# A change to a kernel

A Trainium2 kernel in raw Bass. Each change is traced through the code before it is run; then its result is given, and at the end why.

## The inputs

From the reference program:

~~~python
D_MODEL = 1024
BATCH = 1
SEQ = 256
DEPTH = 2
CTX_LEN = 256
GRID_W = 64
MIX_WIDTH = D_MODEL
A_WIDTH = MIX_WIDTH // 2
A_GROUPS = 4
A_GROUP_CH = A_WIDTH // A_GROUPS
A_CHUNK = 128
NA_HEADS = 8
NA_HEAD_DIM = (MIX_WIDTH - A_WIDTH) // NA_HEADS
NA_WIDTH = NA_HEADS * NA_HEAD_DIM
NA_WIN_ROWS = 8
NA_WIN_COLS = 16
O_NA_Q = 2 * A_WIDTH
O_NA_K = O_NA_Q + NA_WIDTH
O_NA_V = O_NA_K + NA_WIDTH
AB_IN_WIDTH = O_NA_V + NA_WIDTH
FN_WIDTH = MIX_WIDTH // 2
FN_GROUPS = 4
FN_GROUP_CH = FN_WIDTH // FN_GROUPS
GLA_HEADS = 4
GLA_VAL_WIDTH = MIX_WIDTH - FN_WIDTH
GLA_KEY_WIDTH = GLA_VAL_WIDTH // 2
GLA_DK = GLA_KEY_WIDTH // GLA_HEADS
GLA_DV = GLA_VAL_WIDTH // GLA_HEADS
GLA_LOW_RANK = 16
GLA_GATE_TEMP = 16.0
GLA_CHUNK = 64
O_Q = FN_WIDTH
O_K = O_Q + GLA_KEY_WIDTH
O_V = O_K + GLA_KEY_WIDTH
O_G = O_V + GLA_VAL_WIDTH
O_A = O_G + GLA_VAL_WIDTH
CD_IN_WIDTH = O_A + 2 * GLA_LOW_RANK
FFN_HIDDEN = -(-8 * D_MODEL // (3 * 256)) * 256
ROPE_BASE = 10000.0
RMS_EPS = 1e-6
def setup_inputs(seed=0):
    out = dict(first_inputs(seed))
    for name, value in second_inputs(seed + 1).items():
        if name != "x":
            out[name + "_2"] = value
    return out
def setup_inputs(seed=0):
    import zlib
    import numpy as np
    out = dict(_drawn_inputs(seed))
    spreads = {}
    factors = {'ab_sgu_norm_w': 4.17,
     'ab_sgu_b': 4.471,
     'ab_rel_bias': 4.228,
     'cd_decay_b_fwd': 5.575,
     'cd_decay_b_bwd': 6.329,
     'cd_head_norm_w': 4.107,
     'ev_ckv_gain_2': 6.802,
     'ev_sinks_2': 52.553,
     'od_pe_k_2': 37.632,
     'od_pe_v_2': 4.453}
    for name, (base, spread) in spreads.items():
        noise = np.random.default_rng([zlib.crc32(name.encode()), seed]).standard_normal(out[name].shape)
        drawn = base * np.exp(spread * noise) if base else spread * noise
        out[name] = jnp.asarray(drawn.astype(out[name].dtype))
    for name, factor in factors.items():
        out[name] = (out[name] * factor).astype(out[name].dtype)
    return out
~~~

## The kernel

This version passes the check below. Parts that the changes do not touch are left out, as marked.

~~~python
from contextlib import ExitStack
import itertools
import math
import numpy as np
import concourse.bass as bass
from concourse import mybir
F32 = mybir.dt.float32
U32 = mybir.dt.uint32
F32R = mybir.dt.float32r
BF16 = mybir.dt.bfloat16
ALU = mybir.AluOpType
ACT = mybir.ActivationFunctionType
AX_X = mybir.AxisListType.X
P = 128
D = 1024
DC = D // P
SEQ = 256
CTX = 256
TT = SEQ + CTX
FFN = 2816
FC = FFN // P
# ... lines 22 to 24 left out
LARGE = 3e38
# ... lines 26 to 28 left out
TILES = 16
SLOT = TILES * P
RING = 6
BANKS = 8
# ... lines 33 to 53 left out
SLOTS_ADA = 16 * DC // TILES
# ... lines 55 to 63 left out
SLOTS_FFN = FC * 3 * DC // TILES
SLOTS_MOE = EXPERTS * (FE // P) * 3 * DC // TILES
SLOTS_EXPERT = SLOTS_MOE // EXPERTS
FFN_AT = [SLOTS_ADA + 10 + 4]
# ... lines 68 to 74 left out
    def up(self, name, n=1):
        self.count[name] = self.count.get(name, 0) + n
        v = self.count[name]
        return v + self.i * self.per[name] if self.i is not None and name in self.per else v
    def enter(self, i, per):
        self.i, self.per, self.before = i, per, dict(self.count)
# ... lines 81 to 86 left out
def build(nc, stream, ada_stream, c_rows, small, x_t, ctx_t, mem_t, ab_bias, sgu, t5_bias, band_bias, cmp_bias, out):
    with ExitStack() as ctx:
        def sb(name, cols, dt=F32):
            return ctx.enter_context(nc.sbuf_tensor(name, [P, cols], dt))
        sems = {}
        def sem(name):
            if name not in sems:
                sems[name] = ctx.enter_context(nc.semaphore(name))
            return sems[name]
        with ExitStack() as plain:
            ring, hs, arena = (plain.enter_context(nc.sbuf_tensor(name, [P, cols], F32)) for name, cols in (
# ... lines 98 to 100 left out
        ring_part, hs_part = sb("ring_part", RING * SLOT, F32R), sb("h_part", DC * TT, F32R)
# ... lines 102 to 113 left out
        filler = sb("filler", SEQ, BF16)
        PS = [ctx.enter_context(nc.psum_tensor(f"bank{i}", [P, 512], F32)) for i in range(BANKS)]
        xv = xs[:, :].rearrange("p (c t) -> p c t", c=DC)
        hv = hs[:, :].rearrange("p (c t) -> p c t", c=DC)
        h_part = hs_part[:, :].rearrange("p (c t) -> p c t", c=DC)
        modv = mod[:, :].rearrange("p (l n s) -> p l n s", l=2, n=48)
        scalev = mod_scale[:, :].rearrange("p (l m c s) -> p l m c s", l=2, m=2, c=DC)
        def small_at(name, pattern=None, **dims):
            a, w = COL[name]
            v = consts[:, a:a + w]
            return v.rearrange(pattern, **dims) if pattern else v
        ident, ones = small_at("ident"), small_at("ones")
        neg_sinks = neg_sink[:, :].rearrange("p (g i) -> p g i", g=2)
        def area(at, cols, pattern=None, **dims):
            assert at + cols <= ARENA, (at, cols)
            v = arena[:, at:at + cols]
            return v.rearrange(pattern, **dims) if pattern else v
        def part_area(at, cols, pattern=None, **dims):
            v = arena_part[:, at:at + cols]
            return v.rearrange(pattern, **dims) if pattern else v
# ... lines 134 to 140 left out
        cmpv = area(CMPB, 512, "p (q h n) -> p q h n", q=2, h=16)
# ... lines 142 to 148 stand in the diff
        ada_row = area(4096, 2048)
# ... lines 150 to 177 left out
        slot_high = [part_area(13312 + SLOT * i, SLOT) for i in range(2)]
        next_high = part_area(10240, DC * SEQ, "p (c t) -> p c t", c=DC)
        cd_high = part_area(6144, DC * TT, "p (c t) -> p c t", c=DC)
        lowrank_high, lowrank_low = (part_area(12288 + 256 * i, 256, "p (c n) -> p c n", c=DC) for i in range(2))
        def next_slot_high(j, slots, at=8192):
            first = FFN_AT[j] + SLOTS_FFN
            highs = {first + 1 + i: slot_high[(first + i) % 2] for i in range(slots - 1)}
            return highs | {first: part_area(at, SLOT)}
# ... lines 186 to 194 stand in the diff
        g_silu = area(2560, 1024, "p (h t) -> p h t", h=4)
# ... lines 196 to 198 left out
        states = area(8192, 2048, "p (d c n e) -> p d c n e", d=2, c=2, n=4)
        qe = area(10240, 1024, "p (d c t) -> p d c t", d=2, c=2)
# ... lines 201 to 228 left out
        q_oT = area(0, 2048, "p (c t) -> p c t", c=8)
        kcT, vcT, ksT, kwT = (area(2048 + 256 * i, 256) for i in range(4))
# ... lines 231 to 240 stand in the diff
                      hv[:, 4:8, SEQ:TT].rearrange("p (t j) e -> p t j e", t=2)]
        x_tok_high = part_area(0, 2048, "p (t e) -> p t e", t=2)
        x_tok_low = part_area(2048, 2048, "p (t e) -> p t e", t=2)
# ... lines 244 to 275 left out
        X2 = slice(0, SEQ)
# ... lines 277 to 283 left out
        def full(b):
            return sem(f"bank_full{b}")
        def free(b):
            return sem(f"bank_free{b}")
# ... lines 288 to 301 left out
            def next_bank(self):
                b = self.round % BANKS
                self.round += 1
                return self.fill(b)
# ... lines 306 to 322 left out
            def emptied(self):
                return self._nth(self.turn - 1)
            def filled(self):
                return self._nth(self.turn - 1) + 1
            def freed(self, turn):
                return free(self._turn(turn)[0]), self._nth(turn) + 1
            def all_freed(self, first, n):
                return [self.freed(t) for t in range(max(first, first + n - BANKS), first + n)]
# ... lines 331 to 378 left out
        def products(book, w, n_out, rhs, cols, kc=DC, ready=None, after=None):
# ... lines 380 to 406 left out
        def token_steps(book, w, lhs, tiles, n=2, cols=512):
# ... lines 408 to 420 left out
        def keep_busy(book, n, cols=SEQ):
# ... lines 422 to 437 left out
        def sum_pe(book, name, at, cols, chunks=DC):
# ... lines 439 to 456 left out
        def rstd_pe(book, cols, busy=0):
# ... lines 458 to 460 left out
        def root_act(book, cols, eps_at, n=D):
# ... lines 462 to 477 left out
        def squares_act(book, cols, ready, sq=None):
# ... lines 479 to 513 left out
        def residual_dve(book, l, m, sides, between=None):
# ... lines 515 to 575 left out
        def norm_act(book, n, highs=None, sq=None, before=None):
# ... lines 577 to 613 left out
                        .then_inc(sem("ln_ready"), 1)
# ... lines 615 to 623 left out
                        .then_inc(sem("ln_ready"), 1)
            return shift_stream
        def norm_dve(book, n, evict, ahead, add, between=None, highs=None):
# ... lines 627 to 641 left out
                ahead(c, guess).then_inc(sem("begun"), 1)
# ... lines 643 to 654 left out
            book.eng.wait_ge(sem("begun"), begun)
# ... lines 656 to 707 left out
        def ln_pe(book, ready, at=X2):
# ... lines 709 to 721 left out
        def ln_act(book, n, at=X2):
# ... lines 723 to 741 left out
        def ln_residual_dve(book, between=None):
# ... lines 743 to 754 left out
        def split_slot(book, n, i, used=None, per=RING, highs=None, cols=SLOT):
            if used is not None:
                book.eng.wait_ge(sem("slots_used"), used if i is None else used + i * per)
            landed = 16 * (n // RING + 1)
            book.eng.wait_ge(sem(f"slot_landed{n % RING}"), landed if i is None else landed + i * (16 * per // RING))
            at = slice(n % RING * SLOT, n % RING * SLOT + cols)
            high = (highs[n] if highs else slot_high[n % 2])[:, 0:cols]
            round_dve(book, high, ring[:, at])
            low_dve(ring_part[:, at], ring[:, at], high).then_inc(sem("slot_split"), 1)
        def slot_high_act(book, n, highs, fresh=False, used=None):
            if not fresh:
                book.eng.wait_ge(sem("slots_used"), n if used is None else used)
            book.eng.wait_ge(sem(f"slot_landed{n % RING}"), 16 * (n // RING + 1))
            nc.scalar.activation(highs[n], ring[:, n % RING * SLOT:(n % RING + 1) * SLOT], ACT.Copy)\
                .then_inc(sem("slot_rounded"), 1)
        def slot_low_dve(book, n, highs):
            at = slice(n % RING * SLOT, (n % RING + 1) * SLOT)
            book.eng.wait_ge(sem("slot_rounded"), book.up("slot_rounded"))
            low_dve(ring_part[:, at], ring[:, at], highs[n]).then_inc(sem("slot_split"), 1)
        def next_slots_act(book, j, highs, back=DC + 1):
# ... lines 775 to 787 left out
        def half_low_dve(book, n, highs, part):
            cols = SLOT // 2
            if part == 0:
                book.eng.wait_ge(sem("slot_rounded"), book.up("slot_rounded"))
            at = slice(n % RING * SLOT + part * cols, n % RING * SLOT + (part + 1) * cols)
            ins = low_dve(ring_part[:, at], ring[:, at], highs[n][:, part * cols:(part + 1) * cols])
            if part:
                ins.then_inc(sem("slot_split"), 1)
        def mixed_act(book, high):
# ... lines 797 to 806 stand in the diff
                    split_slot(book, n + 3, None, used=n + 3, highs=highs)
            return between
        def rms_split_act(book, l, m, sides, ready, sq=None):
# ... lines 810 to 820 left out
        def rms_split_dve(book, l, m, sides, high=None, spread=None):
# ... lines 822 to 841 left out
        def ln_act_split(book, n, high=None):
# ... lines 843 to 846 left out
            nc.scalar.activation(mean[:, :], PS[b][:, 0:SEQ // 4], ACT.Identity, scale=1.0 / D).then_inc(free(b), 1)
# ... lines 848 to 866 left out
                        .then_inc(sem("ln_ready"), 1)
            return shift_stream
        def ln_dve(book, n, split=False, at=X2, high=None, gap=None):
# ... lines 870 to 895 left out
        def split_product(book, w, out_ap, high, low, start, stop, tile=None, highs=None):
            first = w.t % TILES == 0 if tile is None else tile == 0
            if first:
                book.eng.wait_ge(sem("slot_split"), book.up("slot_split"))
# ... lines 900 to 908 left out
        def split_products(book, w, n_out, high, low, cols, highs, ready="in_split", after=None):
            pair = []
            for n in range(2):
                pair.append(book.next_bank())
                book.eng.wait_ge(free(pair[-1]), book.emptied())
            for k in range(DC):
                book.eng.wait_ge(sem(ready), book.up(ready))
                for n, b in enumerate(pair):
                    m = split_product(book, w, PS[b][:, 0:cols], high[:, k, 0:cols], low[:, k, 0:cols],
                                      k == 0, k == DC - 1, tile=n * DC + k, highs=highs)
                    if k == DC - 1:
                        m.then_inc(full(b), 1)
            w.t += TILES
            if after:
                for n in range(2):
                    after(n, book.turn - 2 + n)
            more_split_products(book, w, n_out - 2, high, low, cols, highs, after)
        def more_split_products(book, w, n_out, high, low, cols, highs, after=None):
            for n in range(n_out):
                b = book.next_bank()
                book.eng.wait_ge(free(b), book.emptied())
                for k in range(DC):
                    m = split_product(book, w, PS[b][:, 0:cols], high[:, k, 0:cols], low[:, k, 0:cols],
                                      k == 0, k == DC - 1, highs=highs)
                m.then_inc(full(b), 1)
                if after:
                    after(n + 2, book.turn - 1)
        def split_token_products(book, w, high, low, tiles, highs, n=2, cols=512):
# ... lines 937 to 944 left out
                    book.eng.wait_ge(sem("slot_split"), book.up("slot_split"))
# ... lines 946 to 958 left out
        def ffn_block_pe(book, w, low, cols, nf, first_use=False, after=None):
# ... lines 960 to 1005 left out
        def ffn_block_act(book, cols, nf, down_turns=DC):
# ... lines 1007 to 1014 left out
        def ffn_block_dve(book, cols, nf, n, i, ahead, between=None, final=None, chunks=DC):
# ... lines 1016 to 1046 left out
        def ffn_pe(book, w, low, cols, after=None):
# ... lines 1048 to 1056 left out
        def ffn_act(book, cols, before_rest=None, rest_turns=DC):
# ... lines 1058 to 1064 left out
        def ffn_begin_dve(book, j, cols, more=None, clear=True, at=(1, 4)):
# ... lines 1066 to 1073 left out
        def ffn_dve(book, j, cols, keep, final=None, in_loop=None, in_rest=None):
# ... lines 1075 to 1094 left out
        def score_bank(n):
            return n % 4
# ... lines 1097 to 1100 left out
        def score_at(n, cols, skip=0):
            at = AT + STEP // 2 * (n % 6) + skip
            return area(at, cols)
# ... lines 1104 to 1145 left out
        def attention_act(book, steps):
            for what, a in order(len(steps)):
# ... lines 1148 to 1180 left out
                elif st["outs"]:
                    b = book.fill(out_bank(a))
                    book.eng.wait_ge(full(b), book.filled())
                    if st["late"]:
                        for dst, out, factor in st["outs"]:
                            nc.scalar.activation(dst, factor, ACT.Copy).then_inc(sem("out_factor"), 1)
# ... lines 1187 to 1190 left out
        def attention_dve(book, steps):
# ... lines 1192 to 1199 left out
                book.eng.wait_ge(sem("dve_step"), book.up("dve_step"))
            def scale(a):
# ... lines 1202 to 1211 left out
                    nc.vector.tensor_reduce(total, segs, AX_X, ALU.add).then_inc(sem("dve_step"), 1)
# ... lines 1213 to 1216 left out
                nc.vector.reciprocal(r, total).then_inc(sem("dve_step"), 1)
                step_done()
                if st["gate"] is not None:
                    gate = st["gate"]
                    rg = r if len(gate.shape) == 2 else r.rearrange("p (u n) -> p u n", u=gate.shape[1])
                    nc.vector.tensor_tensor(rg, rg, gate, ALU.mult).then_inc(sem("dve_step"), 1)
# ... lines 1223 to 1226 left out
            for what, a in order(len(steps)):
                st = steps[a]
# ... lines 1229 to 1235 stand in the diff
                    taken = []
                    for u, unit in enumerate(units):
                        b = book.fill(score_bank(unit["n"]))
# ... lines 1239 to 1262 left out
                            ins.then_inc(sem("dve_step"), 1)
                            step_done()
                            nc.vector.tensor_scalar(least, least, st["scale"], None, ALU.mult)\
# ... lines 1266 to 1276 left out
                            ins.then_inc(sem("dve_step"), 1)
# ... lines 1278 to 1304 left out
        def step(a, units, n, seg, scale, outs, extra=0, gate=None, mask=None, sink=None, joint=False, keep=None,
                 halves=True, copy_dve=False, late=None):
            whole_seg = score_at(units[0]["n"], n * (seg + extra)).rearrange("p (n k) -> p n k", n=n)
            sink_at = whole_seg[:, :, seg:seg + 1] if sink is not None else None
            used = whole_seg[:, :, 0:seg + 1] if sink is not None else whole_seg[:, :, 0:seg]
            direct = units[0]["direct"] is not None
            return dict(units=units, n=n, segs=used, scale=scale, outs=outs, gate=gate, mask=mask,
                        sink=sink, sink_at=sink_at, joint=joint, keep=keep, halves=halves, copy_dve=copy_dve, late=late,
                        direct=direct, fused=not (direct or joint or mask is not None))
        def unit(n, scores, turns, values, fills=(), direct=None):
            return dict(n=n, scores=scores, turns=turns, values=values, fills=fills, direct=direct)
        def segments(buf, n):
            return buf.rearrange("p (n k) -> p n k", n=n)
        def columns(buf, n):
            return [buf[:, P * j:P * (j + 1)] for j in range(n)]
        def bank_at(b, n, k):
            return PS[b][:, 0:n * k].rearrange("p (n k) -> p n k", n=n)
        def half(h):
            return slice(64 * h, 64 * h + 64)
# ... lines 1324 to 1383 left out
        def band_steps():
            steps = []
            for t, first in ((1, 0), (1, 2), (0, 0)):
# ... lines 1387 to 1389 left out
                for g in range(2):
                    n = 2 * a + g
                    b, r = score_bank(n), half(g)
                    buf = segments(score_at(2 * a, heads * (seg + 1), g * heads * (seg + 1)), heads)
                    units.append(unit(
# ... lines 1395 to 1399 left out
                        fills=[(buf[:, i, 0:seg], bank_at(b, heads, seg)[:, i, :],
# ... lines 1401 to 1408 left out
        def cross_steps(layer):
            xk, xvv = mem_keys[layer], mem_values[layer]
            steps = []
            for h in range(4):
                b, o = score_bank(h), out_bank(h)
                one = unit(
# ... lines 1415 to 1419 left out
                steps.append(step(h, [one], 2, SEQ, 128 ** -0.5, [(hv[:, h, X2], PS[o][:, X2])], copy_dve=True))
            return steps
# ... lines 1422 to 1440 stand in the diff
                    a, units = len(steps), []
                    o, nk = out_bank(a), P * (t + 1)
                    for g in range(2):
# ... lines 1444 to 1446 left out
                        buf = segments(flat, 2 * heads)
                        values, fills = [], []
                        for i in range(heads):
# ... lines 1450 to 1456 stand in the diff
                                       for m in range(2) for k in range(t + 1)]
                            fills += [(buf[:, 2 * i + m, :], bank_at(b, 2 * heads, nk)[:, 2 * i + m, :],
# ... lines 1459 to 1463 left out
                    gate = gates[:, t, :].rearrange("p (g i n) -> p g i n", g=2, n=3)[:, :, i0:i0 + heads, 1:3]
                    gate = gate.rearrange("p g i n -> p g (i n)") if heads == 1 else gate
# ... lines 1466 to 1468 left out
        marks = {}
        @block.tensor
        def _(pe):
# ... lines 1472 to 1488 left out
# ... lines 1489 to 1494 stand in the diff
# ... lines 1495 to 1522 left out
            for n in range(TILES):
                columns, rows = PS[b][:, 2 * n:2 * n + 2], ada_row[0:2, n * P:(n + 1) * P]
# ... lines 1525 to 1655 left out
            values = mem_value_products()
# ... lines 1657 to 1666 left out
            for h in range(4):
# ... lines 1668 to 1672 left out
                                             attT[:, d, h, t, :], start=d == 0, stop=d == 1)
# ... lines 1674 to 1688 stand in the diff
                turns.append((b, bk.emptied()))
            (sums, sums_free), *spreads = turns[:3]
            begun = turns[3:]
            tiles = [w.tiles(TILES)[0] for _ in range(2)]
# ... lines 1693 to 1745 left out
            def small_token_products(name, n):
                b = bk.next_bank()
                pe.wait_ge(free(b), bk.emptied())
                sw = small_at(name, "p (c n) -> p c n", c=DC)
                for t in range(2):
                    for k in range(DC):
                        m = nc.tensor.matmul(PS[b][:, t * n:(t + 1) * n], xv[:, k, t * P:(t + 1) * P], sw[:, k, :],
                                             start=k == 0, stop=k == DC - 1)
                m.then_inc(full(b), 1)
# ... lines 1755 to 1798 left out
            def cross(n):
                keep_busy(bk, 1)
                products(bk, w, 4, x_x, SEQ, ready=lambda k: pe.wait_ge(sem("ln_ready"), bk.up("ln_ready")))
# ... lines 1802 to 1806 left out
            bk.up("ln_ready", 8)
            keep_busy(bk, 2)
# ... lines 1809 to 1818 stand in the diff
                b = bk.next_bank()
                pe.wait_ge(free(b), bk.emptied())
                for q in range(32):
                    s, jj, r = q // TILES, q % TILES, 32 * (q % 4)
                    m = nc.tensor.matmul(PS[b][r:r + 32, 0:P], blk[:, kv, q, :], parts[s][:, jj * P:(jj + 1) * P],
                                         start=q < 4, stop=q >= 28)
# ... lines 1825 to 1837 stand in the diff
            for g in range(2):
                m = nc.tensor.matmul(PS[b][half(g), 0:15], small_at("w2_k"), hid[0][:, g, 0:15], start=True, stop=True)
# ... lines 1840 to 1842 left out
            for j in range(4):
                for g in range(2):
# ... lines 1845 to 1850 stand in the diff
            normed(lambda after: split_products(bk, w, DC, od_mixed, h_part, SEQ, od_out_high, ready="mixed_split",
# ... lines 1852 to 1854 left out
            pair = []
            for t in range(2):
# ... lines 1857 to 1863 stand in the diff
                                         start=k == 0, stop=k == DC - 1)
                    if k == DC - 1:
                        m.then_inc(full(b), 1)
            for t in range(2):
                for hc in range(2):
                    b = bk.next_bank()
                    pe.wait_ge(free(b), bk.emptied())
                    for c in range(4):
# ... lines 1872 to 1877 stand in the diff
            nc.tensor.matmul(PS[b][:, 0:8], small_at("earlier"), e_one[:, 0, :], start=True, stop=True)
            nc.tensor.matmul(PS[b][:, 8:16], ones, e_one[:, 0, :], start=True, stop=False)
# ... lines 1880 to 1885 stand in the diff
# ... lines 1886 to 2030 left out
        def _(act):
            bk = Book(act)
            def to(dst, func=ACT.Copy, rows=slice(0, P), cols=TT, scale=1.0):
                b = bk.next_bank()
                act.wait_ge(full(b), bk.filled())
                nc.scalar.activation(dst, PS[b][rows, 0:cols], func, scale=scale).then_inc(free(b), 1)
# ... lines 2037 to 2195 left out
            for c in range(DC):
# ... lines 2197 to 2200 left out
                nc.scalar.activation(next_high[:, c, :], xv[:, c, X2], ACT.Copy).then_inc(sem("in_high"), 1)
# ... lines 2202 to 2229 left out
            def split_high(n, i=None):
# ... lines 2231 to 2234 left out
                nc.scalar.activation(high, ring[:, where], ACT.Copy).then_inc(sem("moe_high"), 1)
# ... lines 2236 to 2243 left out
            bk.up("in_split", 6 * DC)
# ... lines 2245 to 2259 stand in the diff
            cross(4)
# ... lines 2261 to 2267 left out
            def gathered():
                for n, b in enumerate(GATHER_BANKS):
                    bk.fill(b)
                    act.wait_ge(full(b), bk.filled())
                    dst = (x_e_high if n < 4 else x_e_low)[:, 2 * (n % 4):2 * (n % 4) + 2, :]
# ... lines 2273 to 2287 left out
            with nc.scalar.Fori(0, times) as i:
# ... lines 2289 to 2302 left out
                def down_high(e, n):
                    b = bk.fill(4 + n)
                    act.wait_ge(full(b), bk.filled())
                    nc.scalar.activation(acc_high[:, n * 512:(n + 1) * 512], PS[b][:, :], ACT.Copy,
                                         scale=slot_gate[:, e:e + 1]).then_inc(sem("acc_high"), 1)
# ... lines 2308 to 2332 left out
        def _(dve):
            bk = Book(dve)
            def to(dst, rows=slice(0, P), cols=TT):
                b = bk.next_bank()
                dve.wait_ge(full(b), bk.filled())
                nc.vector.tensor_copy(dst, PS[b][rows, 0:cols]).then_inc(free(b), 1)
# ... lines 2339 to 2347 left out
                nc.vector.tensor_tensor(values, values, biases, ALU.add).then_inc(sem("dve_step"), 1)
                dve.wait_ge(sem("dve_step"), bk.up("dve_step"))
# ... lines 2350 to 2390 left out
            nc.vector.reciprocal(stats[:, 20:24], stats[:, 20:24]).then_inc(sem("dve_step"), 1)
            dve.wait_ge(sem("dve_step"), bk.up("dve_step"))
# ... lines 2393 to 2533 left out
                    nc.vector.scalar_tensor_tensor(z, z, 0.0, soft[:, d, c, :], ALU.min, ALU.subtract).then_inc(sem("dve_step"), 1)
                    dve.wait_ge(sem("dve_step"), bk.up("dve_step"))
# ... lines 2536 to 2555 left out
                dve.wait_ge(sem("dve_step"), bk.up("dve_step"))
                nc.vector.tensor_tensor(x, x, rope_tmp[:, c, :], ALU.add).then_inc(sem("dve_step"), 1)
                dve.wait_ge(sem("dve_step"), bk.up("dve_step"))
# ... lines 2559 to 2604 left out
                                ins.then_inc(sem("dve_step"), 1)
                                dve.wait_ge(sem("dve_step"), bk.up("dve_step"))
# ... lines 2607 to 2623 left out
                        ins.then_inc(sem("dve_step"), 1)
                        dve.wait_ge(sem("dve_step"), bk.up("dve_step"))
# ... lines 2626 to 2689 left out
                    nc.vector.max(top8[:, t, :], src).then_inc(sem("dve_step"), 1)
                    dve.wait_ge(sem("dve_step"), bk.up("dve_step"))
                    nc.vector.match_replace(wk, top8[:, t, :], src, -3e38).then_inc(sem("dve_step"), 1)
                    dve.wait_ge(sem("dve_step"), bk.up("dve_step"))
                nc.vector.tensor_tensor(wk, wk, s, ALU.is_equal).then_inc(sem("dve_step"), 1)
                dve.wait_ge(sem("dve_step"), bk.up("dve_step"))
                nc.vector.tensor_scalar(wk, wk, NEG, None, ALU.mult).then_inc(sem("dve_step"), 1)
# ... lines 2697 to 2707 left out
            between = mixed_low_dve(bk, ev_mixed, EV_OUT, ev_out_high)
# ... lines 2709 to 2717 left out
            def keep_x(c):
                if c == 0:
                    dve.wait_ge(sem("ln_ready"), 2 * DC)
# ... lines 2721 to 2724 left out
            def level_x(c, guess):
                return nc.vector.tensor_tensor(xv[:, c, X2], xv[:, c, X2], PS[guess][:, X2], ALU.subtract)
# ... lines 2727 to 2750 stand in the diff
                    win = bass.AP(part.tensor, part.offset, [list(part.ap[0]), [1, 32], [16, 15]])
                    emb = small_at(pe_name)[half(g), :].rearrange("p (q z) -> p q z", z=1)
# ... lines 2753 to 2781 stand in the diff
                where, high = moe_slot(n)
                low_dve(ring_part[:, where], ring[:, where], high).then_inc(sem("moe_split"), 1)
# ... lines 2784 to 2812 left out
            def x_low(n):
                b = bk.order[x_first + n][0]
                dve.wait_ge(sem("x_tok_high"), bk.up("x_tok_high"))
                t, cols = n // 2, slice(n % 2 * 512, (n % 2 + 1) * 512)
                nc.vector.tensor_tensor(x_tok_low[:, t, cols], PS[b][:, :], x_tok_high[:, t, cols].bitcast(F32),
                                        ALU.subtract).then_inc(free(b), 1)
# ... lines 2819 to 2834 left out
            x_low(1)
            dve.wait_ge(sem("chosen"), bk.up("chosen", 2))
# ... lines 2837 to 2842 stand in the diff
                for t in range(2):
# ... lines 2844 to 2852 left out
            nc.vector.tensor_scalar(whole[:, 0:1], passes_f[:, 1:2], float(EXPERTS), None, ALU.add)\
# ... lines 2854 to 2860 stand in the diff
            nc.vector.tensor_scalar(w1, e, 1.0, None, ALU.add).then_inc(sem("dve_step"), 1)
# ... lines 2862 to 2878 left out
            dve.wait_ge(sem("ln_ready"), 5 * DC)
# ... lines 2880 to 2946 left out
        def _(pool):
            pool.dma_start(consts[:, 0:N_EARLY], small[:, 0:N_EARLY]).then_inc(sem("small_landed"), 16)
            nc.gpsimd.memset(filler[:, :], 1.0).then_inc(sem("filler_set"), 1)
# ... lines 2950 to 2972 left out
            pool.wait_ge(sem("in_split"), marks["cd_normed"])
# ... lines 2974 to 2979 left out
            for t in range(2):
                pool.wait_ge(sem("score_added"), 8 * (t + 1))
                nc.gpsimd.affine_select(out=idx_score[:, t, :], in_=idx_score[:, t, :], compare_op=ALU.is_ge,
                                        fill=NEG, base=t * P, pattern=[[-1, SEQ]], channel_multiplier=1)\
# ... lines 2984 to 2994 stand in the diff
# ... lines 2995 to 3024 left out
            sp.wait_ge(sem("ln_ready"), LN_EVENTS)
            sp.dma_start(out.rearrange("p (c t) -> p c t", c=DC), xv[:, :, SEQ:TT]).then_inc(sem("out_stored"), 16)
            sp.wait_ge(sem("out_stored"), 16)
def _by_column(w):
    k, n = w.shape
    return w.reshape(k // P, P, n // P, P).transpose(2, 0, 1, 3).reshape(-1, P, P)
def _by_row(w):
    k, n = w.shape
    return w.reshape(k // P, P, n // P, P).transpose(0, 2, 1, 3).reshape(-1, P, P)
# ... lines 3034 to 3053 left out
def _paired(n, apart):
    return np.concatenate([np.arange(64) + 64 * h for i in range(apart) for h in (i, i + apart)])[:n]
# ... lines 3056 to 3126 left out
def _layout(i):
# ... lines 3128 to 3132 left out
    tiles = [_by_row(i["ada_w"][0][:, 0:2048]), _by_column(w[:, 0:512]), _by_row(w[:, 512:1024]),
# ... lines 3134 to 3149 left out
    def cross(l):
        return [_by_column(i["xa_w_q_2"][l]), _by_column(i["xa_w_o_2"][l])]
# ... lines 3152 to 3163 stand in the diff
        tiles += _moe_tiles(i["moe_w_gate_2"][0, e], i["moe_w_up_2"][0, e], i["moe_w_down_2"][0, e])
# ... lines 3165 to 3185 left out
    def turned(x):
# ... lines 3187 to 3204 left out
~~~

## The check

Each version is built for the chip and then run in the instruction-level simulator with its race detector on. The run must end, and the outputs must be finite and agree with the reference within bounds. A version can fail by a data race, a semaphore race, a deadlock, NaN or inf, wrong values, a read of memory that it has not written, or a refusal by the build. The simulator fills memory that was never written with NaN and refuses most reads of bytes that still belong to an earlier tile.

## Change 1, to the kernel above

~~~diff
--- before.py
+++ after.py
@@ -142,7 +142,7 @@
         STEP = 1032
         AT = T5 - 3 * STEP - 2048 - 1024 - 144
         pt_buf = [area(AT + 3 * STEP + 512 * i, 512) for i in range(4)]
-        pt_cmp = [[area(AT + 3 * STEP + 2048 + 512 * t + 256 * u, 256) for u in range(2)] for t in range(2)]
+        pt_cmp = [area(AT + 3 * STEP + 2048 + 512 * t, 512) for t in range(2)]
         att_stats = area(AT + 3 * STEP + 3072, 144, "p (i k n) -> p i k n", i=3, k=3)
         sqv = area(0, DC * TT, "p (c t) -> p c t", c=DC)
         sq_ev = area(15360, DC * SEQ, "p (c t) -> p c t", c=DC)
@@ -186,9 +186,12 @@
         cd_slot_high = next_slot_high(0, 8, 10240)
         EV_OUT, OD_OUT = FFN_AT[2] - 8, FFN_AT[2] + SLOTS_FFN + 11
         ev_out_high = {EV_OUT + n: part_area(at, SLOT) for n, at in enumerate((0, 4352, 13312, 0))}
-        od_out_high = {OD_OUT + n: part_area(at, SLOT) for n, at in enumerate((8192, 10240, 15360, 8192))}
+        od_out_high = {OD_OUT + n: part_area(at, SLOT) for n, at in enumerate((8192, 6144, 15360, 8192))}
         ev_mixed, od_mixed = (part_area(at, DC * SEQ, "p (c t) -> p c t", c=DC) for at in (6400, 13312))
-        ev_slot_high, od_slot_high = next_slot_high(1, 8), next_slot_high(2, 7)
+        ev_slot_high = next_slot_high(1, 8)
+        OD_AT = FFN_AT[2] + SLOTS_FFN
+        od_slot_high = {OD_AT: part_area(8192, SLOT)}
+        od_slot_high |= {OD_AT + n: slot_high[(OD_AT + i) % 2] for i, n in enumerate((1, 2, 7, 8, 9, 10))}
         fT = area(0, 1024, "p (g t) -> p g t", g=4)
         q_ro = area(1024, 512, "p (c t) -> p c t", c=2)
         k_ro = area(1536, 1024, "p (c t) -> p c t", c=2)
@@ -231,10 +234,10 @@
         vs_vw = area(3072, 512, "p (t e) -> p t e", t=2)
         blk = area(3584, 2048, "p (v q n) -> p v q n", v=2, q=32)
         hid = [area(5632 + 32 * i, 32, "p (g n) -> p g n", g=2) for i in range(2)]
-        kcmpT = area(5696, 16)
-        v_cmp = area(6208, 512, "p (j g e) -> p j g e", j=4, g=2)
+        kcmpT = area(5696, 32)
+        v_cmp = area(3584, 512, "p (j g e) -> p j g e", j=4, g=2)
         gates = area(5856, 96, "p (t e) -> p t e", t=2)
-        quarters = [area(5952 + P * i, P) for i in range(2)]
+        quarters = [area(4096 + 1024 * i, P) for i in range(2)]
         xq = area(0, 1024, "p (c t) -> p c t", c=4)
         mem_keys = [area(10272, 1024, "p (c t) -> p c t", c=4), hv[:, 0:4, SEQ:TT]]
         mem_values = [area(11296, 1024, "p (t e) -> p t e", t=2).rearrange("p t (j e) -> p t j e", j=2),
@@ -797,10 +800,12 @@
             book.eng.wait_ge(*book.freed(book.turn - 1))
             for c in range(DC):
                 nc.scalar.activation(high[:, c, :], hv[:, c, X2], ACT.Copy).then_inc(sem("mixed_high"), 1)
-        def mixed_low_dve(book, high, n, highs):
+        def mixed_low_dve(book, high, n, highs, split=None):
             for c in range(DC):
                 book.eng.wait_ge(sem("mixed_high"), book.up("mixed_high"))
                 low_dve(h_part[:, c, X2], hv[:, c, X2], high[:, c, :]).then_inc(sem("mixed_split"), 1)
+            if split:
+                book.eng.wait_ge(sem("slot_split"), split)
             split_slot(book, n + 2, None, highs=highs)
             def between(c):
                 if c == 3:
@@ -1229,7 +1234,7 @@
                 units, segs, n = st["units"], st["segs"], st["n"]
                 if what == "S":
                     for unit in units:
-                        if unit["n"] >= 6:
+                        if unit["n"] - 6 in turned:
                             b, nth = book.order[turned[unit["n"] - 6]]
                             book.eng.wait_ge(full(b), nth + 1)
                     least = att_stats[:, a % 3, 0, 0:n]
@@ -1422,19 +1427,18 @@
         def nsa_steps():
             steps = []
             for t in range(2):
-                a, units = len(steps), []
-                for g in range(2):
-                    n = 2 * a + g
-                    b, r = score_bank(n), half(g)
-                    buf = score_at(2 * a, 256, 256 * g)
-                    units.append(unit(
-                        n, [(PS[b][:, 16 * i:16 * i + 15], q_oT[r, i, t * P:(t + 1) * P], kcmpT[r, 0:15])
-                            for i in range(8)],
-                        columns(buf, 2), [],
-                        fills=[(segments(buf, 8)[:, :, 0:15], bank_at(b, 8, 16)[:, :, 0:15],
-                                cmpv[:, t, 8 * g:8 * g + 8, 0:15])]))
+                a = len(steps)
+                n, buf = 2 * a, score_at(2 * a, 512)
+                b = score_bank(n)
+                by_group = buf.rearrange("p (g i k) -> p g i k", g=2, i=8)[:, :, :, 0:15]
+                from_bank = PS[b][:, 0:256].rearrange("p (i g k) -> p g i k", g=2, i=8)[:, :, :, 0:15]
+                one = unit(
+                    n, [(PS[b][:, 32 * i:32 * i + 32], q_oT[:, i, t * P:(t + 1) * P], kcmpT[:, :]) for i in range(8)],
+                    columns(buf, 4), [],
+                    fills=[(by_group, from_bank,
+                            cmpv[:, t, :, :].rearrange("p (g i) n -> p g i n", g=2)[:, :, :, 0:15])])
                 gate = gates[:, t, :].rearrange("p (h n) -> p h n", n=3)[:, :, 0]
-                steps.append(step(a, units, 16, 15, 1.0, [], extra=17, gate=gate, joint=True, keep=pt_cmp[t]))
+                steps.append(step(a, [one], 16, 15, 1.0, [], extra=17, gate=gate, joint=True, keep=[pt_cmp[t]]))
             keys = area(2048 + 512, 512, "p (n k) -> p n k", n=2)
             for t, heads in ((1, 1), (0, 2)):
                 for i0 in range(0, 8, heads):
@@ -1450,7 +1454,7 @@
                             h = i0 + i
                             to = PS[o][r, i * P:(i + 1) * P]
                             j, blk_at = h % 4, h // 4
-                            values.append((to, v_cmp[:, j, g, :], pt_cmp[t][g][:, blk_at * P:(blk_at + 1) * P],
+                            values.append((to, v_cmp[:, j, g, :], pt_cmp[t][:, (2 * g + blk_at) * P:(2 * g + blk_at + 1) * P],
                                            True, False))
                             values += [(to, vs_vw[:, k, P * m + g * 64:P * m + (g + 1) * 64],
                                         probs(n, (2 * i + m) * (t + 1) + k), False, m == 1 and k == t)
@@ -1489,6 +1493,10 @@
             def warm(n):
                 for _ in range(n):
                     nc.tensor.matmul(PS[BANKS - 1][:, X2], filler[:, 0:P], filler[:, :], start=True, stop=True)
+            def warm_spare(b, n):
+                pe.wait_ge(free(b), bk.filled_in[b])
+                for _ in range(n):
+                    nc.tensor.matmul(PS[b][:, X2], filler[:, 0:P], filler[:, :], start=True, stop=True)
             pe.wait_ge(sem("filler_set"), 1)
             warm(70)
             pe.wait_ge(sem("small_landed"), 16)
@@ -1674,15 +1682,18 @@
                 m.then_inc(full(b), 1)
             for taken in states_done:
                 pe.wait_ge(*taken)
-            for h in range(4):
-                b = bk.next_bank()
-                pe.wait_ge(free(b), bk.emptied())
-                r, c = half(h % 2), h // 2
+            for c in range(2):
+                pair = []
+                for _ in range(2):
+                    pair.append(bk.next_bank())
+                    pe.wait_ge(free(pair[-1]), bk.emptied())
                 for n in range(4):
                     for d in range(2):
-                        m = nc.tensor.matmul(PS[b][:, n * 64:(n + 1) * 64], states[r, d, c, n, :],
-                                             qe[r, d, c, n * 64:(n + 1) * 64], start=d == 0, stop=d == 1)
-                m.then_inc(full(b), 1)
+                        for hh, b in enumerate(pair):
+                            m = nc.tensor.matmul(PS[b][:, n * 64:(n + 1) * 64], states[half(hh), d, c, n, :],
+                                                 qe[half(hh), d, c, n * 64:(n + 1) * 64], start=d == 0, stop=d == 1)
+                            if n == 3 and d == 1:
+                                m.then_inc(full(b), 1)
             turns = []
             for _ in range(3 + 4):
                 b = bk.next_bank()
@@ -1809,10 +1820,8 @@
             normed(lambda after: ffn_pe(bk, w, h_part, SEQ, after))
             marks["od_split"] = bk.count["slot_split"]
             keep_busy(bk, 1)
-            split_products(bk, w, 12, next_high, h_part, SEQ, od_slot_high)
-            split_token_products(bk, w, next_high, h_part, 2, od_slot_high, n=1, cols=2 * P)
-            pe.wait_ge(sem("ln_ready"), bk.up("ln_ready", DC))
-            small_token_products("w_gates", 48)
+            split_products(bk, w, 6, next_high, h_part, SEQ, od_slot_high)
+            quarters_taken = []
             for kv in range(2):
                 pe.wait_ge(sem("windows_ready"), bk.up("windows_ready"))
                 parts = w.slots(2)
@@ -1825,13 +1834,18 @@
                     if jj == 0:
                         m.then_inc(sem("slots_used"), 1)
                 m.then_inc(full(b), 1)
+                quarters_taken.append(bk.freed(bk.turn - 1))
+            more_split_products(bk, w, 2, next_high, h_part, SEQ, od_slot_high)
+            hidden_taken = []
             for kv in range(2):
-                pe.wait_ge(*bk.freed(bk.turn - 2))
+                pe.wait_ge(*quarters_taken[kv])
                 b = bk.next_bank()
                 pe.wait_ge(free(b), bk.emptied())
                 nc.tensor.matmul(PS[b][:, 0:32], quarters[kv], small_at("fold"), start=True, stop=True)\
                     .then_inc(full(b), 1)
-            for taken in bk.all_freed(bk.turn - 2, 2):
+                hidden_taken.append(bk.freed(bk.turn - 1))
+            more_split_products(bk, w, 2, next_high, h_part, SEQ, od_slot_high)
+            for taken in hidden_taken:
                 pe.wait_ge(*taken)
             b = bk.next_bank()
             pe.wait_ge(free(b), bk.emptied())
@@ -1845,6 +1859,10 @@
                     m = nc.tensor.matmul(PS[b][32 * j:32 * j + 15, g * 64:(g + 1) * 64], hid[1][:, g, 0:15],
                                          small_at("w2_v"), start=True, stop=True)
             m.then_inc(full(b), 1)
+            pe.wait_ge(sem("ln_ready"), bk.up("ln_ready", DC))
+            small_token_products("w_gates", 48)
+            more_split_products(bk, w, 2, next_high, h_part, SEQ, od_slot_high)
+            split_token_products(bk, w, next_high, h_part, 2, od_slot_high, n=1, cols=2 * P)
             for taken in bk.all_freed(bk.turn - 8, 8):
                 pe.wait_ge(*taken)
             attention_pe(bk, nsa_steps())
@@ -1857,7 +1875,9 @@
                 pair.append(bk.next_bank())
                 pe.wait_ge(free(pair[-1]), bk.emptied())
             router = small_at("w_router", "p (c n) -> p c n", c=DC)
+            spare = bk.round % BANKS
             for k in range(DC):
+                warm_spare(spare, 4)
                 pe.wait_ge(sem("ln_ready"), bk.up("ln_ready"))
                 for t, b in enumerate(pair):
                     m = nc.tensor.matmul(PS[b][:, 0:EXPERTS], xv[:, k, t * P:(t + 1) * P], router[:, k, :],
@@ -1872,6 +1892,8 @@
                         m = nc.tensor.transpose(PS[b][:, c * P:(c + 1) * P], xv[:, 4 * hc + c, t * P:(t + 1) * P],
                                                 ident)
                     m.then_inc(full(b), 1)
+            spare = (bk.round + 1) % BANKS
+            warm_spare(spare, 6)
             pe.wait_ge(sem("chosen"), bk.up("chosen", 2))
             b = bk.next_bank()
             pe.wait_ge(free(b), bk.emptied())
@@ -1880,6 +1902,7 @@
             nc.tensor.matmul(PS[b][:, 8:16], small_at("earlier"), e_one[:, 1, :], start=False, stop=True)
             nc.tensor.matmul(PS[b][:, 16:24], ones, e_one[:, 0, :], start=True, stop=False)
             nc.tensor.matmul(PS[b][:, 16:24], ones, e_one[:, 1, :], start=False, stop=True).then_inc(full(b), 1)
+            warm_spare(spare, 20)
             low_done = bk.all_freed(bk.turn - 5, 4)
             x_turns = []
             def gather():
@@ -2245,15 +2268,22 @@
             shift_stream = cross(1)
             ffn_act(bk, SEQ, shift_stream, rest_turns=0)
             norm_act(bk, 2, next_high, before=lambda: next_slots_act(bk, 2, od_slot_high, 5))()
-            for c in range(8):
+            bk.turn += 2
+            for c in range(4):
                 to(q_oT[:, c, :], cols=SEQ, scale=64 ** -0.5)
-            bk.turn += 4 + 2
-            to(gates[:, :, :].rearrange("p t e -> p (t e)"), ACT.Sigmoid, cols=96)
             for kv in range(2):
                 to(quarters[kv], cols=P)
+            for c in range(4, 6):
+                to(q_oT[:, c, :], cols=SEQ, scale=64 ** -0.5)
             for kv in range(2):
                 to(hid[kv].rearrange("p g n -> p (g n)"), ACT.Gelu_apprx_tanh, cols=32)
+            for c in range(6, 8):
+                to(q_oT[:, c, :], cols=SEQ, scale=64 ** -0.5)
             bk.turn += 2
+            to(gates[:, :, :].rearrange("p t e -> p (t e)"), ACT.Sigmoid, cols=96)
+            for n in range(2):
+                slot_high_act(bk, OD_OUT + n, od_out_high, fresh=True)
+            bk.turn += 2 + 2
             attention_act(bk, nsa_steps())
             mixed_act(bk, od_mixed)
             norm_act(bk, 3)
@@ -2727,24 +2757,17 @@
             ffn_dve(bk, 2, SEQ, keep_x)
             marks["od_rounded"] = bk.up("slot_rounded", 2) - 1
             norm_dve(bk, 2, final_x, level_x, final_x, None, next_high)
-            def split_od(n):
-                at = FFN_AT[2] + SLOTS_FFN + n
-                if n == 2:
+            def split_od(n, begun=None):
+                if begun is None:
                     dve.wait_ge(sem("slot_split"), marks["od_split"] + 2)
-                split_slot(bk, at, None, used=at if n > 2 else None, highs=od_slot_high)
+                split_slot(bk, OD_AT + n, None, used=None if begun is None else OD_AT + begun + 1, highs=od_slot_high)
             split_od(2)
-            nc.vector.memset(v_cmp[:, :, :, :], 0.0)
             nc.vector.memset(score_at(0, 512), 0.0)
             nc.vector.memset(blk[:, :, :, :], 0.0).then_inc(sem("blk_cleared"), 1)
-            bk.turn += 8
-            for n in range(3, 6):
-                split_od(n)
-            to(kcT, cols=SEQ)
-            split_od(6)
-            for dst in (vcT, ksT, kwT):
+            for dst in (kcT, vcT):
                 to(dst, cols=SEQ)
             for kv, (src, pe_name) in enumerate(((kcT, "pe_k"), (vcT, "pe_v"))):
-                dve.wait_ge(*bk.freed(bk.turn - 4 + kv))
+                dve.wait_ge(*bk.freed(bk.turn - 2 + kv))
                 dve.wait_ge(sem("blk_cleared"), 1)
                 for g in range(2):
                     part = src[half(g), :]
@@ -2753,29 +2776,42 @@
                     m = nc.vector.tensor_tensor(blk[half(g), kv, :, 16 * g:16 * g + 15], win,
                                                 emb.broadcast_to([64, 32, 15]), ALU.add)
                 m.then_inc(sem("windows_ready"), 1)
-            for t in range(2):
-                to(vs_vw[:, t, :], cols=2 * P)
-            dve.wait_ge(*bk.freed(bk.turn))
-            bk.turn += 1
-            nc.vector.memset(score_at(2, 512), 0.0)
-            for t in range(2):
-                g0 = gates[:, t, 0:48:3]
-                nc.vector.tensor_scalar(g0, g0, small_at("cmp_row_ok")[:, t:t + 1], None, ALU.mult).then_inc(sem("dve_step"), 1)
-                dve.wait_ge(sem("dve_step"), bk.up("dve_step"))
-            split_slot(bk, OD_OUT, None, highs=od_out_high)
-            bk.turn += 4
+            split_od(7, begun=2)
+            split_od(8, begun=3)
+            bk.turn += 4 + 2
+            dve.wait_ge(*bk.freed(bk.turn - 2))
+            nc.vector.memset(kcmpT, 0.0)
+            nc.vector.memset(v_cmp[:, :, :, :], 0.0).then_inc(sem("dve_step"), 1)
+            dve.wait_ge(sem("dve_step"), bk.up("dve_step"))
+            bk.turn += 2 + 2 + 2
+            split_od(9, begun=8)
             b = bk.next_bank()
             dve.wait_ge(full(b), bk.filled())
-            nc.vector.tensor_copy(kcmpT[:, 0:15], PS[b][:, 0:15]).then_inc(free(b), 1)
+            for g in range(2):
+                ins = nc.vector.tensor_copy(kcmpT[half(g), 16 * g:16 * g + 15], PS[b][half(g), 0:15])
+            ins.then_inc(free(b), 1)
             b = bk.next_bank()
             dve.wait_ge(full(b), bk.filled())
             for j in range(4):
                 rows = slice(32 * j, 32 * j + 15)
                 ins = nc.vector.tensor_copy(v_cmp[rows, j, :, :].rearrange("p g e -> p (g e)"), PS[b][rows, 0:P])
             ins.then_inc(free(b), 1)
-            split_slot(bk, OD_OUT + 1, None, highs=od_out_high)
+            split_od(10, begun=9)
+            dve.wait_ge(*bk.freed(bk.turn))
+            bk.turn += 1
+            for t in range(2):
+                g0 = gates[:, t, 0:48:3]
+                nc.vector.tensor_scalar(g0, g0, small_at("cmp_row_ok")[:, t:t + 1], None, ALU.mult).then_inc(sem("dve_step"), 1)
+                dve.wait_ge(sem("dve_step"), bk.up("dve_step"))
+            for dst in (ksT, kwT):
+                to(dst, cols=SEQ)
+            bk.up("slot_rounded", 2)
+            for t in range(2):
+                to(vs_vw[:, t, :], cols=2 * P)
+            nc.vector.memset(score_at(2, 512), 0.0).then_inc(sem("dve_step"), 1)
+            dve.wait_ge(sem("dve_step"), bk.up("dve_step"))
             attention_dve(bk, nsa_steps())
-            between = mixed_low_dve(bk, od_mixed, OD_OUT, od_out_high)
+            between = mixed_low_dve(bk, od_mixed, OD_OUT, od_out_high, marks["od_split"] + 9)
             norm_dve(bk, 3, *mixed_ops(), between)
             def split_low(n):
                 dve.wait_ge(sem("moe_high"), bk.up("moe_high"))
@@ -2837,6 +2873,7 @@
             for ps in range(PASSES):
                 ins = nc.vector.tensor_copy(e_in[:, :, 8 * ps:8 * ps + 8], e_one[:, :, :])
             ins.then_inc(sem("dve_step"), 1)
+            x_low(2)
             b = bk.next_bank()
             dve.wait_ge(full(b), bk.filled())
             for ps in range(PASSES):
@@ -2854,7 +2891,6 @@
                 .then_inc(sem("passes_known"), 1)
             choose(slice(0, 2), (0, 1))
             pick_tokens()
-            x_low(2)
             x_low(3)
             dve.wait_ge(sem("top_exp"), bk.up("top_exp"))
             e, w1, w2 = (stats[:, 34 + 2 * n:36 + 2 * n] for n in range(3))
@@ -2984,11 +3020,14 @@
                     .then_inc(sem("score_masked"), 1)
             pool.wait_ge(*marks["cross_taken"])
             nc.gpsimd.memset(down_acc[:, :, X2], 0.0).then_inc(sem("acc_cleared"), 1)
-            for k in range(2):
-                n = FFN_AT[2] + SLOTS_FFN + k
+            for k in range(4):
+                n = OD_AT + k if k < 2 else OD_OUT + k - 2
                 at = slice(n % RING * SLOT, (n % RING + 1) * SLOT)
+                if k == 2:
+                    pool.wait_ge(sem("slot_split"), marks["od_split"] + 7)
                 pool.wait_ge(sem("slot_rounded"), marks["od_rounded"] + k)
-                nc.gpsimd.tensor_tensor(ring_part[:, at], ring[:, at], od_slot_high[n].bitcast(F32), ALU.subtract)\
+                high = (od_slot_high if k < 2 else od_out_high)[n]
+                nc.gpsimd.tensor_tensor(ring_part[:, at], ring[:, at], high.bitcast(F32), ALU.subtract)\
                     .then_inc(sem("slot_split"), 1)
         @block.sync
         def _(sp):
@@ -3152,12 +3191,13 @@
     tiles += cross(0)
     tiles += _ffn_tiles(i["ff_w_gate_2"][0], i["ff_w_up_2"][0], i["ff_w_down_2"][0])
     w = i["od_w_in_2"][0]
-    tiles.append(_by_column(np.concatenate(
-        [w[:, 0:1024][:, _paired(1024, 8)], w[:, 1024:1280], w[:, 1280:1408], w[:, 1536:1664]], 1)))
-    tiles.append(_by_row(np.concatenate([w[:, 1408:1536], w[:, 1664:1792]], 1)))
+    q = w[:, 0:1024][:, _paired(1024, 8)]
+    tiles.append(_by_column(np.concatenate([w[:, 1024:1280], q[:, 0:512]], 1)))
     for n in ("od_w1_k_2", "od_w1_v_2"):
         w1 = i[n][0].reshape(32, 64, P)
         tiles.append(np.concatenate([w1, w1], 1))
+    tiles.append(_by_column(np.concatenate([q[:, 512:1024], w[:, 1280:1408], w[:, 1536:1664]], 1)))
+    tiles.append(_by_row(np.concatenate([w[:, 1408:1536], w[:, 1664:1792]], 1)))
     tiles.append(_by_column(i["od_w_out_2"][0][_paired(1024, 8)]))
     tiles += cross(1)
     for e in range(EXPERTS):
~~~

### Trace

1. Hunks in order.
 - `pt_cmp` becomes one 512-column area per t, over the same span.
 - `od_out_high[1]` moves from 10240 to 6144, and `od_slot_high` gets keys 0, 1, 2, 7..10 from `OD_AT`.
 - `kcmpT` becomes 32 wide; `v_cmp` moves to 3584 and `quarters` to 4096 and 5120, all over `blk` except `kcmpT`.
 - `mixed_low_dve` gains a `slot_split` wait. The score-reuse test becomes `in turned`.
 - `nsa_steps` uses one unit per t for compressed scores.
 - `warm_spare` is added; the GLA heads are paired over two banks.
 - The PE, ACT, DVE and Pool orders of the od projection change, `x_low(2)` moves up, and Pool splits two more slots. The weight tiles are reordered to match.

2. Weight slots. `_by_column` of 256+512 columns is 6*8 = 48 tiles, slots 0..2. Each w1 is 32 tiles, so slots 3,4 and 5,6. `q[:, 512:1024]` with two 128-column parts is 48 tiles, slots 7..9. The by-row part is 8*2 = 16 tiles, slot 10. That totals 11, which agrees with `OD_OUT = ... + 11`. PE consumes `split_products(..., 6)` (slots 0..2), two `w.slots(2)` (3..6), three `more_split_products(..., 2)` (7, 8, 9), then the token product (10). The order matches.

3. Bank turns, with the kc product as turn 0. PE: kc 0, vc 1, q0..3 at 2..5, windows 6,7, q4,5 at 8,9, folds 10,11, q6,7 at 12,13, kcmp 14, v_cmp 15, gates 16, ks/kw 17,18, vs_vw 19,20.
 - ACT: `bk.turn += 2`, four q, two quarters, two q, two hid, two q, skip 2, gates at 16, skip 4. It ends at 21.
 - DVE: two `to`, `+= 4 + 2` to 8, `+= 2 + 2 + 2` to 14, kcmp, v_cmp, `freed(16)`, skip 1, four `to`. It ends at 21.
 All three agree.

4. Does an overlay on `blk` destroy live data? `blk[:,0]` is 3584..4608 and `blk[:,1]` is 4608..5632. `quarters[0]` (4096..4224) is written by ACT after the full of turn 6, when the kv=0 products have finished. `quarters[1]` (5120..5248) waits for turn 7, after the kv=1 products. `v_cmp` (3584..4096) is cleared after `dve.wait_ge(*bk.freed(bk.turn - 2))`, which is turn 6 freed, so the kv=0 reads have ended; it does not touch either quarter. `kcmpT` at 5696..5728 begins where `hid[1]` ends and stops before `gates` at 5856. These overlays hold.

5. Slot highs. `enumerate((1, 2, 7, 8, 9, 10))` gives slots 1, 7, 9 one buffer and 2, 8, 10 the other. `slots_used` rises at a slot's first tile in the w1 loop (`if jj == 0`), so a count of `OD_AT+begun+1` means that slot `begun` has begun and the earlier ones are finished on the in-order PE. The rise inside `split_product` is in a left-out line. Split 7 waits for slot 2 begun (1 finished), split 8 for slot 3 (2 finished), split 9 for slot 8 (7 finished), split 10 for slot 9 (8 finished). Each is the right predecessor.

6. Can these waits make a cycle? Split 8 needs w1-k begun, which needs `windows_ready`; DVE issues both window sums before splits 7 and 8. Split 9 needs slot 8 begun, which follows both folds; these need `quarters_taken`, supplied by ACT after turns 6 and 7. ACT then waits for q4, which needs only split 7. Split 10 needs slot 9 begun: PE passes kcmp, v_cmp and gates first, and DVE has only to have split slot 9. `hidden_taken` is supplied by ACT after q4,5. No cycle appears.

7. `slot_split` values from `od_split`: Pool 1,2; DVE slot 2 waits for 2 and gives 3; slots 7..10 give 4..7; Pool waits for `od_split + 7` and gives 8,9; DVE waits for `od_split + 9` before slot 13. Increments from the two engines never interleave. `slot_rounded`: Pool waits for `od_rounded + k`, k = 0..3; ACT raises it twice early and twice in `slot_high_act`. DVE's `bk.up("slot_rounded", 2)` keeps its count aligned.

8. New high buffers. ACT writes 8192..10240 only after gates are full, so slot 0's PE reads are done, and Pool's read preceded them. 6144..8192 is no longer touched by `v_cmp` or `quarters`, and `next_high` (10240..12288), still needed for later products, is no longer overwritten. Slot 11 sits in ring place of slot 5 and slot 12 of slot 6; `slot_high_act` waits for `slot_landed`. Slot 13's high at 15360 comes after the attention. The value of `T5` is left out, so score areas cannot be placed absolutely, but their extents are unchanged.

9. Compressed scores. `kcmpT` is cleared, then rows `half(g)` get columns `16 * g:16 * g + 15`, so a K=128 product keeps the groups apart. The bank holds (i,g,k) = 8*2*16 = 256 columns, and the fill reorders to (g,i,k) with 32 per head: 512. Column 32*(8g+h) falls in block 2g+h//4, row 32*(h%4). The value product reads `pt_cmp[t][:, (2 * g + blk_at) * P:...]` with `v_cmp` rows 32j. The indices agree. Padding columns are zeroed by the memsets of `score_at(0, 512)` and `score_at(2, 512)`. The PSUM operand has three free dims, within the 4-D layout the Trainium skill gives for an operand, and only one tensor input is from PSUM.

10. Skipped unit numbers. Cmp units are n=0 and n=2; later steps have n=4,5,6,7,... For n=7, key 1 is absent, but its buffer begins at AT+512 and n=0 covered AT..AT+512. n=9 is alike with n=2 over AT+1032..1544 against its buffer at AT+1544. n=6 and n=8 still wait. Transposes are four columns per unit, equal to the other nsa units (1*2*2 and 2*2*1). The omitted copy code is not decided here.

11. `warm_spare` waits for `free(b)` at `bk.filled_in[b]` and writes a bank with no reader; PE later reuses it in its own order. During the router loop the chunk producers do not wait on PE, so no cycle shows. The definition of `filled_in` is left out.

12. GLA pairing: the heads are 2c and 2c+1, with `states[half(hh), d, c, ...]` as before. Two row tiles now run together, and the Trainium skill's PSUM page says that row tiles collide only in one bank; each head has its own bank here. Per bank, d=0 then d=1 close each n before the next start.

13. `x_low(2)` runs after `x_low(1)` in the same order of `x_tok_high`. The transposes precede the `chosen` wait on PE. ACT's order is left out, so a cycle is not excluded, but nothing printed makes one.

14. Weighing: no printed line fails. The riskiest new access is `v_cmp` and `quarters` over `blk`, closed by `dve.wait_ge(*bk.freed(bk.turn - 2))` and the full waits in ACT's `to`. What doubt is left lies in the omitted attention code and in ACT's order around `x_tok_high`. The forecast is a pass.

Verdict before the run: it passes the check (chance of passing: 77 in 100).

### Result

The version passed the check.

## Why change 1 passed

A near version failed with a semaphore race:

~~~text
SemaphoreRace: DVE (I-20309) increments semaphore 122:slot_split from 142 to 143 and is not ordered after PE (I-7802)'s wait for it >= 141, which can be met by Pool (I-22995) (incremented it to 141) and also by this update: on hardware the wait may pass after either.
~~~

From that version to this one:

~~~diff
--- before.py
+++ after.py
@@ -801,8 +801,10 @@
             for c in range(DC):
                 nc.scalar.activation(high[:, c, :], hv[:, c, X2], ACT.Copy).then_inc(sem("mixed_high"), 1)
-        def mixed_low_dve(book, high, n, highs):
+        def mixed_low_dve(book, high, n, highs, split=None):
             for c in range(DC):
                 book.eng.wait_ge(sem("mixed_high"), book.up("mixed_high"))
                 low_dve(h_part[:, c, X2], hv[:, c, X2], high[:, c, :]).then_inc(sem("mixed_split"), 1)
+            if split:
+                book.eng.wait_ge(sem("slot_split"), split)
             split_slot(book, n + 2, None, highs=highs)
             def between(c):
@@ -2810,5 +2812,5 @@
             dve.wait_ge(sem("dve_step"), bk.up("dve_step"))
             attention_dve(bk, nsa_steps())
-            between = mixed_low_dve(bk, od_mixed, OD_OUT, od_out_high)
+            between = mixed_low_dve(bk, od_mixed, OD_OUT, od_out_high, marks["od_split"] + 9)
             norm_dve(bk, 3, *mixed_ops(), between)
             def split_low(n):
~~~

The new split of labour on `slot_split` could most easily have broken. Before the change DVE split `OD_OUT` and `OD_OUT + 1` itself, with two `split_slot(bk, OD_OUT...)` calls, so its own order put the next split behind them. Now Pool makes those two increments, and DVE makes the next one in `mixed_low_dve`.

From the diff, Pool gives `marks["od_split"]` plus 8 and 9, and DVE gives plus 10. The message's 141 and 143 fit a mark of 133: Pool reaches 141, then 142, and DVE goes from 142 to 143. The near version has no wait on `slot_split` in front of DVE's split. DVE's increment could therefore also meet PE's wait for 141, meant for Pool's first of the two slots.

The passing lines are `if split:` and `book.eng.wait_ge(sem("slot_split"), split)`, with `marks["od_split"] + 9`, that is 142 on that reading. DVE's increment then follows both Pool increments, so the wait for 141 is already met without it. In the other direction `pool.wait_ge(sem("slot_split"), marks["od_split"] + 7)` holds Pool behind DVE's slots. The rule, that an increment which a wait does not count must be ordered after that wait or after the increments that it counts, fits the message.

On a chip. No chip run of this version is shown, and a pass in the simulator leaves that open.

The trace in hindsight. The forecast was right. Step 7 decided it: it listed the increments of both engines and closed on DVE's wait for `od_split + 9` before slot 13, exactly the line the near version lacks. Its 1 to 9 recount: with a mark of 133 its 8 and 9 are the message's 141 and 142, and DVE's next increment is the 143.

Step 14 ranked the `v_cmp` and `quarters` overlay riskiest instead; that also holds, through the free of turn 6 for `v_cmp` and ACT's full waits on turns 6 and 7 for `quarters`. Left-out lines carried part of steps 5 (`split_product`), 10 (attention copies), 11 (`filled_in` and the router chunk producers) and 13 (ACT's order). The simulator pass settles those doubts for this program in the simulator only.

To carry over. When part of a run of increments on one semaphore moves from one engine to another, check at each handover that the next engine's increment is ordered after the previous engine's increments, as by a wait for the last of them, or after the waits that count those increments. Queue order inside one engine no longer gives that.
